# Transformer trunk with gated linear, sparse, memory attention and feed-forward layers

A Trainium2 kernel in Tile, and a series of changes to it. Each change is traced through the code, then its result is given.

The trunk keeps its activations and weights as high and low float32r parts made by `split_to` and `wget`, and its projections add three matmul products per block in PSUM. Weights stream through the tags `wraw`, `wh` and `wl`; `wget` converts them on the scalar and vector engines while the tensor engine works. Each attention layer also attends to a memory: `mem_kv` builds stacked keys and values from tiles of the right-side pool `memp`, then `mem_att` duplicates the queries by DMA, splits them and interleaves ten score and transpose steps with `fill()`, which advances generators of other projections. Semaphores and slots follow from tracked reads and writes; `behind` adds an edge that only fixes the order in the schedule.

## The inputs

The reference program's inputs, by name, type and shape:

~~~text
x: float32 [1, 512, 1024]
mem: float32 [1, 256, 1024]
norm_mix: float32 [2, 1024]
norm_mem: float32 [2, 1024]
w_mem_kv: float32 [2, 1024, 512]
w_out: float32 [2, 1024, 1024]
norm_ffn: float32 [2, 1024]
w_up: float32 [2, 1024, 5632]
conv_w: float32 [2, 3, 5632]
conv_b: float32 [2, 5632]
w_down: float32 [2, 2816, 1024]
gla_w_in: float32 [1, 1024, 2576]
gla_w_gate_up: float32 [1, 16, 384]
gla_b_gate: float32 [1, 384]
gla_out_norm: float32 [1, 192]
nsa_w_in: float32 [1, 1024, 1060]
kv_norm: float32 [1024]
w_kv_shared: float32 [1024, 1536]
cmp_pos: float32 [2, 32, 64]
cmp_w1: float32 [2, 2048, 128]
cmp_b1: float32 [2, 128]
cmp_w2: float32 [2, 128, 64]
cmp_b2: float32 [2, 64]
rel_bias: float32 [32, 12]
final_norm: float32 [1024]
~~~

## The kernel

This version passes the check below. Parts that the changes do not touch are left out, as marked.

~~~python
import math
from contextlib import ExitStack
import numpy as np
import concourse.bacc as bacc
import concourse.bass as bass
import concourse.tile as tile
from concourse import mybir
from concourse.bass_utils import run_bass_kernel_spmd
from concourse.masks import make_identity
F32 = mybir.dt.float32
FR = mybir.dt.float32r
AF = mybir.ActivationFunctionType
ALU = mybir.AluOpType
AX = mybir.AxisListType
S = 512
D = 1024
KC = 8
MEM = 256
FFN = 2816
NJ = FFN // 128
EPS = 1e-6
BIG = 1e30
GLA_H, DK, DV = 4, 96, 192
GKV, GMIX = 6, 1
V_GAIN = 0
V_TAP = 64
V_CMPB1 = V_TAP + 2 * 44 * 4
V_POS = V_CMPB1 + 2
V_CMPB2 = V_POS + 32
V_GON = V_CMPB2 + 1
V_N = V_GON + 6
def _blocks(w, cols, width=128):
    a = w[:, cols]
    if a.shape[1] < width:
        a = np.concatenate([a, np.zeros((a.shape[0], width - a.shape[1]), a.dtype)], axis=1)
    return a.reshape(-1, 128, width).transpose(1, 0, 2).reshape(128, -1)
# ... lines 37 to 39 left out
    def add(name, a):
        index.setdefault(name, []).append(len(chunks))
        chunks.append(a)
# ... lines 43 to 93 left out
def pack_vectors(i):
# ... lines 95 to 104 left out
    cols.append(np.tile(i["gla_out_norm"][0], 4).reshape(6, 128).T)
# ... lines 106 to 121 left out
    def bucket(d):
        d = np.maximum(d, 0)
        large = 16 + (np.log(np.maximum(d, 1) / 16.0) / math.log(8.0) * 16).astype(np.int64)
        return np.where(d < 16, d, np.minimum(large, 31))
    def onehot(d):
        oh = np.zeros((33, d.size), np.float32)
        oh[np.where(d < 0, 32, bucket(d)), np.arange(d.size)] = 1.0
        return oh
# ... lines 130 to 151 left out
class Trunk:
    def __init__(self, nc, tc, ctx, I, out, W):
        self.nc, self.tc, self.I, self.out, self.W = nc, tc, I, out, W
        P = lambda name, bufs, **kw: ctx.enter_context(tc.tile_pool(name=name, bufs=bufs, **kw))
# ... lines 156 to 165 left out
    def t(self, pool, shape, tag, dt=F32, bufs=None):
        self.n += 1
        kw = {} if bufs is None else {"bufs": bufs}
        name = f"{tag}_{self.n}"
        n = math.prod(shape[1:])
        if pool in (self.psum, self.dram, self.small) or n % 64 == 0:
            return pool.tile(shape, dt, tag=tag, name=name, **kw)
        flat = pool.tile([shape[0], (n + 63) // 64 * 64], dt, tag=tag, name=name, **kw)[:, :n]
        dims = "abcd"[:len(shape) - 1]
        return flat.rearrange(f"p ({' '.join(dims)}) -> p {' '.join(dims)}", **dict(zip(dims, shape[1:])))
    def ps(self, tag):
        return self.t(self.psum, [128, 512], tag, bufs={"acc": 2, "sc": 2, "pt": 2, "po": 2}[tag])
    def setup(self):
        nc, I = self.nc, self.I
        self.first = self.const.tile([128, 152], F32, tag="first", name="first")[:, 24:32]
# ... lines 181 to 185 left out
        def part(n, c):
            c = slice(512 * c, 512 * c + 512)
            nc.sync.dma_start(self.raw[n][:, c], I["wp"][self.W[("glak", "glaq")[n]][0]][:, c])
# ... lines 189 to 215 left out
    def behind(self, ins, first):
        self.tc.add_manual_dep(ins.ins, first.ins.name, mybir.DependencyInfo(mybir.DependencyClass.NoSync, mybir.DependencyReason.DATA),
                               reason="order")
    def gain(self, n, k):
        return (self.vec[:, 8 * n + k:8 * n + k + 1] if n else self.first[:, k:k + 1])
    def wload(self, i, cols=1024):
        raw = self.t(self.wraw, [128, 1024], "wraw")[:, :cols]
        self.nc.sync.dma_start(raw, self.I["wp"][i][:, :cols])
        return raw
    def wget(self, i, gain=None, ks=range(KC), cols=1024):
        nc = self.nc
        raw = self.wload(i, cols)
        wh = self.t(self.wsp, [128, 1024], "wh", FR)[:, :cols]
        wl = self.t(self.wsp, [128, 1024], "wl", FR)[:, :cols]
        if gain is not None and (gain == GKV or len(ks) == 2):
            n = 1024 // len(ks)
            for r, k in enumerate(ks):
                c = slice(n * r, n * r + n)
                self.split_to(wh[:, c], wl[:, c], raw[:, c], self.gain(gain, k))
            return wh, wl
        if gain is not None:
            a, n = 8 * gain + ks[0], len(ks)
            g = self.vec[:, a:a + n].unsqueeze(2).to_broadcast([128, n, 1024 // n])
            v = raw.rearrange("p (k c) -> p k c", k=n)
            self.behind(nc.gpsimd.tensor_tensor(out=v, in0=v, in1=g, op=ALU.mult), self.powed)
        self.made = nc.scalar.activation(wh, raw, AF.Copy)
        self.left = nc.vector.tensor_tensor(out=wl, in0=raw, in1=wh.bitcast(F32), op=ALU.subtract)
        return wh, wl
# ... lines 244 to 248 left out
    def split_to(self, hi, lo, src, scale=None):
        nc = self.nc
        if scale is None:
            self.made = nc.scalar.activation(hi, src, AF.Copy)
            self.left = nc.vector.tensor_tensor(out=lo, in0=src, in1=hi.bitcast(F32), op=ALU.subtract)
        else:
            self.made = nc.scalar.activation(hi, src, AF.Copy, scale=scale)
            self.left = nc.vector.scalar_tensor_tensor(out=lo, in0=src, scalar=scale, in1=hi.bitcast(F32), op0=ALU.mult, op1=ALU.subtract)
    def split_x(self, gain, ks=range(KC)):
        for k in ks:
            self.x[k] = self.split(self.h[k], self.xp, [128, S], "x", scale=None if gain is None else self.gain(gain, k))
    def projA(self, *a, **kw):
        for _ in self.stepsA(*a, **kw):
            pass
    def stepsA(self, ps, w, M=128, N=S, x=None, late=False, at=()):
# ... lines 264 to 266 left out
        if late:
            steps.sort(key=lambda t: t[1] is wl)
        at = dict(at)
        for n, (k, u, i) in enumerate(steps):
# ... lines 271 to 274 left out
    def projB(self, *a, **kw):
        for _ in self.stepsB(*a, **kw):
            pass
    def stepsB(self, name, first, rows, N, banks, x, gain=None):
        nc = self.nc
        for c in range(KC // rows):
            ks = range(rows * c, rows * c + rows)
            wh, wl = self.wget(self.W[name][first + c], gain, ks, rows * N)
            for r, k in enumerate(ks):
                xh, xl = x[k]
                a, b = wh[:, N * r:N * r + N], wl[:, N * r:N * r + N]
                for t, ps in enumerate(banks):
                    ts = slice(128 * t, 128 * t + 128)
                    for n, (s_, m_) in enumerate(((xh[:, ts], a), (xh[:, ts], b), (xl[:, ts], a))):
                        self.last = nc.tensor.matmul(ps[:, :N], s_, m_, start=k == 0 and n == 0, stop=k == KC - 1 and n == 2)
                    yield
    def sq_step(self, k, src, N, tag="", after=None):
        nc = self.nc
        if k == 0:
            self.sqacc = self.t(self.tmp if not tag else self.mpool, [128, N], "sqacc" + tag, bufs=1)
            ins = nc.scalar.activation(self.sqacc, src, AF.Square)
        else:
            sq = self.t(self.tmp if not tag else self.mpool, [128, N], "sq" + tag, bufs=2)
            ins = nc.scalar.activation(sq, src, AF.Square)
        if after is not None:
            self.behind(ins, after)
        if k:
            nc.vector.tensor_tensor(out=self.sqacc, in0=self.sqacc, in1=sq, op=ALU.add)
# ... lines 303 to 316 left out
    def rms_rows(self, N, tag, after=None, pb=None):
        pb = self.ps("pt") if pb is None else pb
        for t in range(N // 128):
            ins = self.nc.tensor.transpose(pb[:, 128 * t:128 * t + 128], self.rc[:, t:t + 1].to_broadcast([128, 128]), self.ident)
            if after is not None:
                self.behind(ins, after)
        self.rb = self.t(self.tmp if not tag else self.mpool, [128, N], "rb" + tag, bufs=1)
        self.nc.scalar.copy(self.rb, pb[:, :N])
    def rms_at(self, first, second, N=S, tag=""):
        return {first: lambda: self.rms_sums(N, tag), second: lambda: self.rms_rows(N, tag, self.last)}
    def residual(self, m, ps, gain, split=True):
        nc = self.nc
        nc.vector.tensor_tensor(out=self.h[m], in0=ps, in1=self.h[m], op=ALU.add)
        self.sq_step(m, self.h[m], S)
        if split:
            self.split_x(gain, [m])
    def dup(self, dst, src, lo, eng=None):
        for r in range(2):
            self.copied = (eng or self.nc.sync).dma_start(dst[64 * r:64 * r + 64], src[lo:lo + 64])
    def stack_k(self, dst, kd):
        nc = self.nc
        nc.scalar.activation(dst, kd, AF.Copy)
        return nc.vector.tensor_tensor(out=dst[64:], in0=kd[64:], in1=dst[64:].bitcast(F32), op=ALU.subtract)
    def stack_q(self, qf, pool, qpool, bufs=1, eng=None):
        out = []
        for hh in range(2):
            qd = self.t(qpool, [128, S], "qd", bufs=2)
            self.dup(qd, qf, 64 * hh, eng)
            out.append([self.t(pool, [128, S], f"Q{c}{hh}", FR, bufs=bufs) for c in "hl"])
            self.split_to(out[hh][0], out[hh][1], qd)
            if eng is not None:
                self.behind(self.left, self.evacuated)
        return out
    def project_q(self, w, rb, pool, bufs=1, tag="qf"):
        ps = self.ps("acc")
        self.projA(ps, w)
        qf = self.t(pool, [128, S], tag, bufs=bufs)
        self.evacuated = self.nc.vector.scalar_tensor_tensor(out=qf, in0=ps, scalar=-0.125, in1=rb, op0=ALU.mult, op1=ALU.mult)
        return qf
    def mem_kv(self, l, keep, banks="acc"):
        nc, I = self.nc, self.I
        mK = []
        with self.tc.tile_pool(name=f"memp{l}", bufs=2, side="right") as pool:
            mx = []
            self.mpool = pool
            for k in range(KC):
                mt = self.t(pool, [128, MEM], "mt", bufs=3)
                nc.sync.dma_start(mt, I["memT"][128 * k:128 * k + 128, :])
                self.sq_step(k, mt, MEM, "m")
                mh = self.t(pool, [128, MEM], f"mh{k}", FR, bufs=1)
                ml = self.t(pool, [128, MEM], f"ml{k}", FR, bufs=1)
                self.split_to(mh, ml, mt, self.gain(2 + l, k))
                mx.append((mh, ml))
            pk = [self.ps(banks) for _ in range(2)]
            self.projA(pk[0], self.wget(self.W[f"memk{l}"][0]), N=MEM, x=mx, at={12: lambda: self.rms_sums(MEM, "m")})
            w = self.wget(self.W[f"memk{l}"][1])
            if l == 0:
                self.behind(self.made, self.rowed)
            self.projA(pk[1], w, N=MEM, x=mx)
            mV = self.t(keep, [128, 2, MEM], "mV", bufs=1)
            pv = [self.ps("po") for _ in range(2)]
            values = self.stepsB(f"memv{l}", 0, 4, MEM, pv, mx)
            for _ in range(6):
                next(values)
            self.rms_rows(MEM, "m", self.last)
            rc, rb = self.rc, self.rb
            kfs = []
            for m in range(2):
                kfs.append(self.t(pool, [128, MEM], "mkf", bufs=2))
                nc.vector.tensor_tensor(out=kfs[m], in0=pk[m][:, :MEM], in1=rb, op=ALU.mult)
            for m in range(2):
                for hh in range(2):
                    kd = self.t(pool, [128, MEM], "mkd", bufs=1) if m and hh else self.t(pool, [128, MEM], "mt", bufs=3)
                    self.dup(kd, kfs[m], 64 * hh)
                    K = self.t(keep, [128, MEM], f"mK{2 * m + hh}", FR, bufs=1)
                    self.stack_k(K, kd)
                    mK.append(K)
            for _ in values:
                pass
            for t in range(2):
                nc.scalar.activation(mV[:, t, :], pv[t][:, :MEM], AF.Copy, scale=rc[:, t:t + 1])
        return mK, mV
    def mem_att(self, qfs, pool, mK, mV, mo, first, fill, qpool, eng=None):
        nc = self.nc
        Q, P, PT = {}, {}, {}
        def scores(m, qt):
            ts = slice(128 * qt, 128 * qt + 128)
            sc = self.ps("sc")
            for hh in range(2):
                for i in range(2):
                    nc.tensor.matmul(sc[:, MEM * hh:MEM * hh + MEM], Q[m][hh][i][:, ts], mK[2 * m + hh], start=i == 0, stop=i == 1)
            mn = self.t(self.small, [128, 2], "mmn")
            nc.vector.tensor_reduce(out=mn, in_=sc.rearrange("p (h k) -> p h k", h=2), op=ALU.min, axis=AX.X)
            p = P[m, qt] = self.t(pool, [128, 2, MEM], "mP", bufs=3)
            sm = self.t(self.small, [128, 2], "msm")
            for hh in range(2):
                nc.scalar.activation(p[:, hh, :], sc[:, MEM * hh:MEM * hh + MEM], AF.Exp, bias=mn[:, hh:hh + 1], scale=-1.0,
                                     accum_out=sm[:, hh:hh + 1])
            nc.vector.reciprocal(sm, sm)
            for hh in range(2):
                nc.vector.tensor_scalar_mul(p[:, hh, :], p[:, hh, :], sm[:, hh:hh + 1])
        def turn(m, qt, between=None):
            ts = slice(128 * qt, 128 * qt + 128)
            if qt == 0:
                PT[m] = [self.t(pool, [128, 2, S], f"mPT{hh}", bufs=1) for hh in range(2)]
            for hh in range(2):
                pt = self.ps("pt")
                for kt in range(2):
                    nc.tensor.transpose(pt[:, 128 * kt:128 * kt + 128], P[m, qt][:, hh, 128 * kt:128 * kt + 128], self.ident)
                eng = nc.vector.tensor_copy if hh else nc.scalar.copy
                ins = eng(PT[m][hh][:, :, ts], pt[:, :256].rearrange("p (k t) -> p k t", k=2))
                if between and hh == 0:
                    between(ins)
        def out(m):
            po = self.ps("pt")
            for kt in range(2):
                for hh in range(2):
                    g = 2 * m + hh
                    nc.tensor.matmul(po[64 * hh:64 * hh + 64, :], mV[:, kt, 64 * g:64 * g + 64], PT[m][hh][:, kt, :], start=kt == 0, stop=kt == 1)
            def parts(after=None):
                self.split_to(mo[m][0], mo[m][1], po)
                if after is not None:
                    self.behind(self.made, after)
            return parts
        Q[0] = self.stack_q(qfs[0], pool, qpool, eng=eng)
        first()
        for i in range(10):
            if i < 8:
                scores(*divmod(i, 4))
            if i == 3:
                Q[1] = self.stack_q(qfs[1], pool, qpool)
            between = out(0) if i == 6 else None
            if i >= 2:
                turn(*divmod(i - 2, 4), between)
            fill()
        out(1)()
    def gla_layer(self):
        nc, I, tc = self.nc, self.I, self.tc
        with ExitStack() as outer:
            pool = outer.enter_context(tc.tile_pool(name="gla", bufs=1))
            mo = [tuple(self.t(pool, [128, S], f"mo{m}{c}", FR) for c in "hl") for m in range(2)]
            qk = self.t(pool, [DK, 4, 2, 4, 128], "qk")
            la2 = self.t(pool, [128, 4, 2, 384], "la2", FR)
            lev = self.t(pool, [128, 512], "lev", FR)
            v = self.t(pool, [128, 4, 768], "v")
            gnh = self.t(pool, [128, 6], "gnh")
            with tc.tile_pool(name="glap", bufs=1) as pp:
                qps = [self.ps(tag) for tag in ("acc", "acc", "sc")]
                ws = [[self.t(self.wsp, [128, 1024], tag, FR) for tag in ("wh", "wl")] for _ in range(2)]
                first = []
                splits = []
                def chained():
                    for ins, n in ((self.made, 0), (self.left, 1)):
                        if splits:
                            self.behind(ins, splits[0][n])
                    splits[:] = [(self.made, self.left)]
                def row(k):
                    self.split_x(0, [k])
                    chained()
                def halfw(n, c):
                    c = slice(512 * c, 512 * c + 512)
                    self.split_to(ws[n][0][:, c], ws[n][1][:, c], self.raw[n][:, c])
                    chained()
                def begin(*parts):
                    for n, u, i, k in parts:
                        ins = nc.tensor.matmul(qps[n], ws[n][u][:, 128 * k:128 * k + 128], self.x[k][i], start=k + u + i == 0, stop=k == KC - 1 and i == 1)
                        if first:
                            self.behind(ins, first[0])
                        first[:] = [ins]
                H, L, Wl = (0, 0), (0, 1), (1, 0)
                A, B = ((lambda p, k, n=n: (n, *p, k)) for n in range(2))
# ... lines 488 to 503 left out
                for k in range(5, KC):
                    row(k)
                    begin(*(t(p, k) for p in (H, Wl, L) for t in (A, B)))
                self.sq_step(0, self.h[0], S, after=self.made)
                third = self.wget(self.W["glak"][1])
                nc.sync.dma_start(self.vec, I["vec"])
                for k in range(1, KC):
                    self.sq_step(k, self.h[k], S, after=self.made)
                def queries_keys(i, after=None, steps=()):
                    j, r = divmod(i, 2)
                    if i < 3:
                        qp = qps[i]
                    else:
                        qp = self.ps("acc")
                        yield from self.stepsA(qp, self.wget(self.W[("glak", "glaq")[r]][j]), at=steps)
                    sc = DK ** -0.5 if r else 1.0
                    for lo, hi, dst in ((0, DK, qk[:, :, r, j, :]), (DK, 128, qk[32 * j:32 * j + 32, :, r, 3, :])):
                        ins = nc.vector.scalar_tensor_tensor(out=dst, in0=qp[lo:hi].rearrange("p (c t) -> p c t", c=4), scalar=sc,
                                                             in1=rb[lo:hi].rearrange("p (c t) -> p c t", c=4), op0=ALU.mult, op1=ALU.mult)
                        if after is not None:
                            self.behind(ins, after)
                self.projA(qps[2], third, late=True)
                gup = self.t(pp, [128, 384], "gup")
# ... lines 527 to 549 left out
                def value(t):
                    return nc.scalar.activation(v[:, t, 512:], pv[t][:, :256], AF.Copy, scale=rc[:, t:t + 1])
                for t in range(4):
                    nc.vector.tensor_scalar_mul(lrT[:, t], pv[t][:, 256:272], rc[:, t:t + 1])
# ... lines 554 to 558 left out
                def rows():
                    pb = self.ps("po")
                    for t in range(4):
                        self.behind(nc.tensor.transpose(pb[:16, 128 * t:128 * t + 128], lrT[:, t], self.ident), self.last)
                    self.rowed = nc.scalar.activation(lrs[:16], pb[:16], AF.Copy)
                    for t in range(2, 4):
                        self.behind(value(t), self.rowed)
                    nc.vector.tensor_tensor(out=lrs[64:80], in0=pb[:16], in1=lrs[:16].bitcast(F32), op=ALU.subtract)
                def decay(c):
                    z = self.ps(("po", "po", "acc", "pt")[c])
                    for i, g in enumerate(gus):
                        self.behind(nc.tensor.matmul(z[:, :384], lrs[:97, 128 * c:128 * c + 128], g, start=i == 0, stop=i == 1), self.last)
                    nc.scalar.activation(la[:, c, :], z[:, :384], AF.Abs)
                    pz.append(z)
                at = {13 + 3 * c: lambda c=c: decay(c) for c in range(4)}
                at[4] = rows
                for _ in queries_keys(3, None, at):
# ... lines 576 to 581 left out
                def spread(b):
                    for r in range(2):
                        nc.sync.dma_start(lad[64 * r:64 * r + 64, :, b, :], la[64 * b:64 * b + 64])
                spread(0)
                def parts_of_decays():
                    for c in range(4):
                        self.behind(nc.scalar.activation(la2[:, c], lad[:, c], AF.Copy), self.made)
                        self.behind(nc.vector.tensor_tensor(out=la2[64:, c], in0=lad[64:, c], in1=la2[64:, c].bitcast(F32), op=ALU.subtract), self.left)
                        yield
                lds = parts_of_decays()
                with tc.tile_pool(name="memk0", bufs=1, side="right") as mk:
                    mK, mV = self.mem_kv(0, mk, "sc")
                    with tc.tile_pool(name="mema0", bufs=1, side="right") as mp:
                        w = self.wget(self.W["glamq"][0])
                        spread(1)
                        qfs = []
                        for m in range(2):
                            qfs.append(self.project_q(w, rb, self.tmp, bufs=2, tag="sq"))
                            if m == 0:
                                w = self.wget(self.W["glamq"][1])
                        def values():
                            pv = [self.ps("acc" if t < 2 else "po") for t in range(4)]
                            yield from self.stepsB("glav", 0, 2, 512, pv, self.x)
                            for t in range(4):
                                nc.scalar.activation(v[:, t, :512], pv[t], AF.Copy, scale=rc[:, t:t + 1])
                            for i in (4, 5):
                                yield from queries_keys(i)
                        vs = values()
                        upto = lambda n: lambda: [next(vs, None) for _ in range(n)]
                        calls = []
                        def fill():
                            calls.append(0)
                            if len(calls) > 3:
                                next(lds, None)
                            upto(6 if len(calls) < 5 else 9)()
                        self.mem_att(qfs, mp, mK, mV, mo, upto(8), fill, mp, nc.scalar)
                        for _ in vs:
                            pass
            with tc.tile_pool(name="glac", bufs=2) as cp:
                mask = self.t(cp, [128, 64, 7], "mask", bufs=1)
                nc.scalar.dma_start(mask, I["c_mask"].rearrange("p (a b) -> p a b", b=7))
                St = [self.t(cp, [DK, DV], f"S{h}", bufs=1) for h in range(4)]
                Cs = [self.t(cp, [128, 128], f"C{i}", bufs=1) for i in range(3)]
                for C in Cs:
                    nc.gpsimd.memset(C[64:, :64], 0.0)
                self.behind(nc.vector.tensor_scalar_mul(gnh, self.vec[:, V_GON:V_GON + 6], 0.5), self.left)
                sgT = [self.t(cp, [128, S], f"sg{f}", bufs=1) for f in range(6)]
                main = [None] * 6 + mo
                def gates():
                    for f in range(6):
                        wh, wl = self.wget(self.W["glag"][f])
                        ps = self.ps("acc")
                        for k in range(KC):
                            ws = slice(128 * k, 128 * k + 128)
# ... lines 636 to 644 left out
                        yield
                half = lambda n: slice(256 * n, 256 * n + 256)
                def gated(n, fs):
                    for f in fs:
# ... lines 649 to 653 left out
                def parts(n, fs):
                    for f in fs:
                        if main[f] is None:
                            main[f] = (self.t(self.xp, [128, S], "xh", FR), self.t(self.xp, [128, S], "xl", FR))
                        self.split_to(main[f][0][:, half(n)], main[f][1][:, half(n)], sgT[f][:, half(n)])
# ... lines 659 to 663 left out
                def products(c, E, x1, tot, hs):
                    n = hs.stop - hs.start
                    k_, q_ = qk[:, c, 0, hs], qk[:, c, 1, hs]
                    lo, hi = slice(0, 64), slice(64, 128)
                    mul = lambda out, a, b: nc.vector.tensor_tensor(out=out, in0=a, in1=b, op=ALU.mult)
                    for l in range(5, -1, -1):
                        h2 = 1 << l
# ... lines 671 to 685 left out
                def front(c, h, E, x1, tot):
                    pa = self.ps("pt")
                    for l in range(7):
                        for b in range(2):
# ... lines 690 to 692 left out
                            if behind:
                                tc.add_manual_dep(ins.ins, behind.pop().ins.name, mybir.DependencyInfo(mybir.DependencyClass.NoSync, mybir.DependencyReason.DATA),
# ... lines 695 to 698 left out
                    C = Cs[(4 * c + h) % 3]
# ... lines 700 to 702 left out
                    if c < 3:
                        nc.scalar.activation(E[:, 7, h, :64], E[:, 7, h, :64], AF.Copy, scale=tot[:, h, 1:2])
                    return C
                behind = []
                def both_backs(c, p, E, x1, tot, Cs_, ss):
                    hs = (2 * p, 2 * p + 1)
# ... lines 709 to 711 left out
                    if c < 3:
                        for po, h in zip(pos, hs):
                            nc.tensor.transpose(po[:, 384:384 + DK], E[:, 7, h, :], self.ident[:DK, :DK])
                        for po in pos:
                            kTs.append(self.t(cp, [128, DK], "kT"))
                            nc.scalar.copy(kTs[-1], po[:, 384:384 + DK])
                    for i, h in enumerate(hs):
# ... lines 719 to 721 left out
                    for i, h in enumerate(hs):
                        po = pos[i]
                        if c < 3:
                            behind[:] = [nc.tensor.matmul(po[:DK, DV:2 * DV], kTs[i], vv[i], start=True, stop=True)]
                            if c == 0:
                                nc.vector.tensor_copy(St[h], po[:DK, DV:2 * DV])
# ... lines 728 to 733 left out
                def norm(c, p, ss, pos):
                    for i in range(2):
                        h = 2 * p + i
                        nc.scalar.activation(v[:, c, DV * h:DV * h + DV], pos[i][:, :DV], AF.Copy, scale=ss[:, i:i + 1])
                out_w, out_ps = {}, {}
                def first_parts(m):
                    out_w[m] = self.wget(self.W["out0"][m])
                    out_ps[m] = self.ps("acc" if m < 2 else "sc")
                    yield from self.out_part(out_ps[m], out_w[m], main, (6, 7), True)
# ... lines 743 to 754 left out
                def norms():
                    while late:
                        norm(*late.pop())
# ... lines 758 to 770 left out
                for c in range(4):
# ... lines 772 to 777 left out
                    if more:
                        new = decayed()
                        E = new[0]
# ... lines 781 to 821 left out
    def out_part(self, ps, w, main, ks, start, cols=slice(0, S)):
        stop = cols.stop == S and not start
        for k in ks:
            o = slice(128 * k, 128 * k + 128)
            for i, (a, b) in enumerate(((w[0], main[k][0]), (w[1], main[k][0]), (w[0], main[k][1]))):
                self.nc.tensor.matmul(ps[:, cols], a[:, o], b[:, cols], start=start and i == 0 and k == ks[0], stop=stop and k == 5 and i == 2)
                yield
    def w_out(self, l, main, first=0, lead=3):
        ws, banks = {}, {}
        def part(m, ks, start):
            for _ in self.out_part(banks[m], ws[m], main, ks, start):
                pass
# ... lines 834 to 845 left out
    def ffn(self, l, last):
        nc = self.nc
        with self.tc.tile_pool(name=f"ffn{l}", bufs=2) as pool:
# ... lines 849 to 913 left out
        def turn(t, half):
            turned[t, half] = self.ps(banks[t, half])
            for k in range(4 * half, 4 * half + (2 if t == 3 and half else 4)):
                ins = nc.tensor.transpose(turned[t, half][:, 128 * (k % 4):128 * (k % 4) + 128], self.hg[k][:, tile(t)], self.ident)
                if last and half:
                    self.behind(ins, last[0])
        def mean(x, n, e):
            r = self.t(self.small, [128, n], f"rc{n}", bufs=4 if n == 3 else 2)
            nc.vector.tensor_scalar(r, x, 1.0 / D, e, op0=ALU.mult, op1=ALU.add)
            return r
# ... lines 924 to 1007 left out
    def nsa_layer(self):
        nc, I, tc = self.nc, self.I, self.tc
        with ExitStack() as outer:
            pool = outer.enter_context(tc.tile_pool(name="nsa", bufs=1))
            mo = [tuple(self.t(pool, [128, S], f"mo{m}{c}", FR) for c in "hl") for m in range(2)]
            K = [self.t(pool, [128, 2, S], f"K{g}", FR) for g in range(4)]
            V = self.t(pool, [128, 4, 8, 64], "V")
# ... lines 1015 to 1022 left out
            with tc.tile_pool(name="nsap", bufs=2) as pp:
                T = [self.t(pp, [128, 4, S], f"T{j}", bufs=1) for j in range(2)]
# ... lines 1025 to 1089 left out
                for j in range(2):
# ... lines 1091 to 1097 left out
                    TP = []
# ... lines 1099 to 1143 left out
            qp = outer.enter_context(tc.tile_pool(name="nsaq", bufs=1))
# ... lines 1145 to 1147 left out
            def pe(ins):
                if last:
                    tc.add_manual_dep(ins.ins, last[0].ins.name, mybir.DependencyInfo(mybir.DependencyClass.NoSync, mybir.DependencyReason.DATA),
# ... lines 1151 to 1167 left out
            def queries(a):
# ... lines 1169 to 1178 left out
                def parts(hh):
                    Qs[a].append([self.t(qp, [128, S], f"Q{c}{hh}", FR, bufs=1) for c in "hl"])
                    self.split_to(Qs[a][hh][0], Qs[a][hh][1], qd[hh])
                if a == 0:
                    yield
                    for hh in range(2):
                        self.behind(strip(hh), self.copied)
                    yield
                    parts(0)
# ... lines 1188 to 1194 left out
            def scores(s):
                a, qts = steps[s]
                for hh in range(2):
                    g = (a + 6 * hh) // 3
                    Q, st = Qs[a][hh], strips[a][hh]
                    f = self.t(self.small, [128, 2, 2], "ssm", bufs=6)
                    for j, qt in enumerate(qts):
                        n = 128 * (qt + 1)
                        ts = slice(128 * qt, 128 * qt + 128)
                        P = Ps[a, qt, hh] = self.t(wp, [128, 2, n], f"P{qt}", bufs=2)
                        bias = bass.AP(tensor=st.tensor, offset=st.offset + 383 + n, ap=[st.ap[0], [-1, n]])
                        mn = self.t(self.small, [128, 2], "smn", bufs=6)
                        for brs in ((0, 1),) if qt < 2 else ((0,), (1,)):
                            sc = self.ps("po" if brs == (1,) else "sc")
                            for i in range(2):
                                mm(sc[:, :n * len(brs)], Q[i][:, ts], K[g][:, brs[0]:brs[-1] + 1, :n], start=i == 0, stop=i == 1)
                            for br in brs:
                                nc.vector.tensor_tensor_reduce(out=P[:, br, :n], in0=sc[:, n * (br - brs[0]):n * (br - brs[0]) + n], in1=bias, scale=1.0, scalar=3e38,
                                                               op0=ALU.add, op1=ALU.min, accum_out=mn[:, br:br + 1])
                                nc.scalar.activation(P[:, br, :n], P[:, br, :n], AF.Exp, scale=-1.0, bias=mn[:, br:br + 1], accum_out=f[:, j, br:br + 1])
                            if qt == qts[1] and brs[-1]:
                                nc.vector.reciprocal(f, f)
                                gt = bass.AP(tensor=gates.tensor, offset=gates.offset + 36 * qts[0] + 18 * hh + 3 * a + 1,
                                             ap=[gates.ap[0], [36 * (qts[1] - qts[0]), 2], [1, 2]])
                                nc.gpsimd.tensor_tensor(out=f, in0=f, in1=gt, op=ALU.mult)
                                for i, t in enumerate(qts):
                                    P = Ps[a, t, hh]
                                    nc.gpsimd.tensor_tensor(out=P, in0=P, in1=f[:, i, :].unsqueeze(2).to_broadcast([128, 2, 128 * t + 128]), op=ALU.mult)
                            yield
            def compressed(a):
                qf = qfs_[a]
                pc = self.ps("sc")
                for n in range(4):
                    self.halves(pc[:, 64 * n:64 * n + 64], qf[:, 128 * (3 - n):128 * (4 - n)], kcT[:, a // 3], mm)
                Pc = self.t(wp, [128, 4, 2, 32], "Pc", bufs=1)
                nc.gpsimd.memset(Pc[:, :, :, 31:32], 1e-30)
                for hh in range(2):
                    st = strips[a][hh]
                    bias = bass.AP(tensor=st.tensor, offset=st.offset + 864, ap=[st.ap[0], [-128, 4], [-16, 31]])
                    nc.vector.tensor_tensor(out=Pc[:, :, hh, 0:31], in0=pc[:, :256].rearrange("p (n b k) -> p n b k", n=4, b=2)[:, :, hh, 0:31], in1=bias, op=ALU.add)
                Pv = Pc.rearrange("p n b k -> p (n b) k")
                mn = self.t(self.small, [128, 8], "cmn")
                nc.vector.tensor_reduce(out=mn, in_=Pv[:, :, 0:31], op=ALU.min, axis=AX.X)
                nc.vector.tensor_tensor(out=Pv[:, :, 0:31], in0=Pv[:, :, 0:31], in1=mn.unsqueeze(2).to_broadcast([128, 8, 31]), op=ALU.subtract)
                nc.scalar.activation(Pv[:, :, 0:31], Pv[:, :, 0:31], AF.Exp, scale=-1.0)
                yield
                nc.gpsimd.tensor_tensor(out=Pv[:, 6:8, :], in0=Pv[:, 6:8, :], in1=cmask.unsqueeze(1).to_broadcast([128, 2, 32]), op=ALU.mult)
                f = self.t(self.small, [128, 8], "cf")
                nc.vector.tensor_reduce(out=f, in_=Pv, op=ALU.add, axis=AX.X)
                nc.vector.reciprocal(f, f)
                g = bass.AP(tensor=gates.tensor, offset=gates.offset + 108 + 3 * a, ap=[gates.ap[0], [-36, 4], [18, 2]])
                nc.gpsimd.tensor_tensor(out=f.rearrange("p (n b) -> p n b", n=4), in0=f.rearrange("p (n b) -> p n b", n=4), in1=g, op=ALU.mult)
                nc.gpsimd.tensor_tensor(out=Pv, in0=Pv, in1=f.unsqueeze(2).to_broadcast([128, 8, 32]), op=ALU.mult)
                yield
                pt = self.ps("pt")
                for n in range(4):
                    tr(pt[:64, 128 * (3 - n):128 * (4 - n)], Pc[:, n, :, :], self.ident)
                nc.scalar.copy(PcTs[a % 2][:64], pt[:64, :])
                yield
            run = lambda g, n=1: [next(g, None) for _ in range(n)]
            with ExitStack() as ms:
                mk = ms.enter_context(tc.tile_pool(name="memk1", bufs=1, side="right"))
                mK, mV = self.mem_kv(1, mk)
                wp = outer.enter_context(tc.tile_pool(name="nsaw", bufs=1))
                mp = ms.enter_context(tc.tile_pool(name="mema1", bufs=1, side="right"))
                qfs = [self.project_q(self.wget(self.W["nsamq"][m], GMIX), rb, self.tmp, bufs=2, tag="sq") for m in range(2)]
                def values():
                    pv = [self.ps("acc" if t < 2 else "po") for t in range(4)]
                    yield from self.stepsB("nsav", 0, 2, 512, pv, self.x, GKV)
                    for t in range(4):
                        nc.scalar.activation(V[:, t], pv[t].rearrange("p (a d) -> p a d", d=64), AF.Copy, scale=rc[:, t:t + 1])
                def others():
                    gen = project(0)
                    for _ in range(8):
                        yield run(gen, 3)
                    q = queries(0)
                    for i, _ in enumerate(values()):
                        if i == 16:
                            run(q, 2)
                        if i == 24:
                            run(q)
                        yield
                    gen, first = project(1), scores(0)
                    run(c)
                    for i in range(8):
                        if i in (0, 1, 2, 4, 5, 6):
                            run(first)
                        if i == 3:
                            run(c)
                        yield run(gen, 3)
                c = compressed(0)
                vs = others()
                upto = lambda n: lambda: run(vs, n)
                self.mem_att(qfs, mp, mK, mV, mo, upto(8), upto(4), qp)
                for _ in vs:
                    pass
            main = [None] * 6 + mo
            with tc.tile_pool(name="nsac", bufs=2) as cp:
                o = [self.t(cp, [128, S], f"o{a}", bufs=1) for a in range(3)]
                PcTs = [self.t(cp, [128, S], f"PcT{i}", bufs=1) for i in range(2)]
                for PcT in PcTs:
                    nc.gpsimd.memset(PcT[64:], 0.0)
                turned = {}
                def weights_t(s):
                    a, qts = steps[s]
                    for hh in range(2):
                        for qt in qts:
                            n = 128 * (qt + 1)
                            P = Ps.pop((a, qt, hh))
                            PT = PTs[a, qt, hh] = self.t(cp, [128, 2, n], f"PT{qt}")
                            for brs in ((0, 1),) if qt < 2 else ((0,), (1,)):
                                pt = self.ps("pt" if brs != (1,) else "acc" if s < 8 else "sc" if s == 11 else "pt")
                                for j, br in enumerate(brs):
                                    for kt in range(qt + 1):
                                        tr(pt[:, n * j + 128 * kt:n * j + 128 * kt + 128], P[:, br, 128 * kt:128 * kt + 128], self.ident)
                                eng = nc.vector.tensor_copy if qt == 1 or qt == 3 and brs[0] else nc.scalar.copy
                                copied = eng(PT[:, brs[0]:brs[-1] + 1, :], pt[:, :n * len(brs)].rearrange("p (b k) -> p b k", b=len(brs)))
                                turned[eng == nc.scalar.copy] = copied
                                yield
                def values(s):
                    a, qts = steps[s]
                    if qts[0] == 0:
                        pos[a] = self.ps("po")
                    po = pos[a]
                    for qt in qts:
                        ts = slice(128 * qt, 128 * qt + 128)
                        T = [PTs.pop((a, qt, hh)) for hh in range(2)]
                        for hh in range(2):
                            mm(po[64 * hh:64 * hh + 64, ts], vcz[a // 3][:, hh, :], PcTs[a % 2][:, ts], start=True, stop=False)
                        for br in range(2):
                            for kt in range(qt + 1):
                                for hh in range(2):
                                    g = (a + 6 * hh) // 3
                                    mm(po[64 * hh:64 * hh + 64, ts], V[:, kt, 4 * br + g, :], T[hh][:, br, 128 * kt:128 * kt + 128],
                                       start=False, stop=br == 1 and kt == qt)
                        if qt == 2:
                            if a < 3:
                                nc.scalar.copy(o[a], po)
                            else:
                                main[a] = self.split(po, self.xp, [128, S], "x")
                    yield
                main = [None] * 6 + mo
                for s, (a, qts) in enumerate(steps):
                    ahead = scores(s + 1) if s < 11 else iter(())
# ... lines 1339 to 1361 left out
                    if 8 <= s < 11:
                        main[s - 8] = self.split(o[s - 8], self.xp, [128, S], "x")
                        self.behind(self.made, turned[True])
                        self.behind(self.left, turned[False])
                run(values(11))
            self.w_out(1, main)
# ... lines 1368 to 1375 left out
def build(arrays, index):
    nc = bacc.Bacc("TRN2", target_bir_lowering=False, num_devices=1)
    I = {n: nc.dram_tensor(f"in_{n}", a.shape, mybir.dt.from_np(a.dtype), kind="ExternalInput").ap() for n, a in arrays.items()}
    out = nc.dram_tensor("out", (S, D), F32, kind="ExternalOutput").ap()
# ... lines 1380 to 1388 left out
~~~

## The check

Each version is built for the chip and then run in the instruction-level simulator with its race detector on. The run must end, and the outputs must be finite and agree with the reference within bounds. A version can fail by a data race (a PSUM bank conflict among them), a semaphore race, a deadlock, NaN or inf, wrong values, a read of memory that it has not written, or a refusal by the build. The simulator fills memory that was never written with NaN and refuses most reads of bytes that still belong to an earlier tile. Tile gives a tile its slot at its first write; tiles of one tag take their slots in the order in which the code first writes them, while other ready work may be reordered; a deadlock over slots is found when the kernel is built.

## Change 1, to the kernel above

This one passes the check and is taken as given; some later changes start from it.

~~~diff
--- before.py
+++ after.py
@@ -335,7 +335,7 @@
             self.copied = (eng or self.nc.sync).dma_start(dst[64 * r:64 * r + 64], src[lo:lo + 64])
     def stack_k(self, dst, kd):
         nc = self.nc
-        nc.scalar.activation(dst, kd, AF.Copy)
+        self.made = nc.scalar.activation(dst, kd, AF.Copy)
         return nc.vector.tensor_tensor(out=dst[64:], in0=kd[64:], in1=dst[64:].bitcast(F32), op=ALU.subtract)
     def stack_q(self, qf, pool, qpool, bufs=1, eng=None):
         out = []
@@ -356,6 +356,7 @@
     def mem_kv(self, l, keep, banks="acc"):
         nc, I = self.nc, self.I
         mK = []
+        self.later = []
         with self.tc.tile_pool(name=f"memp{l}", bufs=2, side="right") as pool:
             mx = []
             self.mpool = pool
@@ -439,6 +440,9 @@
                     self.behind(self.made, after)
             return parts
         Q[0] = self.stack_q(qfs[0], pool, qpool, eng=eng)
+        if eng is not None:
+            for made, low in self.later:
+                self.behind(made, self.copied)
         first()
         for i in range(10):
             if i < 8:
~~~

## Change 2, on top of change 1

~~~diff
--- before.py
+++ after.py
@@ -337,10 +337,10 @@
         nc = self.nc
         self.made = nc.scalar.activation(dst, kd, AF.Copy)
         return nc.vector.tensor_tensor(out=dst[64:], in0=kd[64:], in1=dst[64:].bitcast(F32), op=ALU.subtract)
-    def stack_q(self, qf, pool, qpool, bufs=1, eng=None):
+    def stack_q(self, qf, pool, homes, bufs=1, eng=None):
         out = []
         for hh in range(2):
-            qd = self.t(qpool, [128, S], "qd", bufs=2)
+            qd = homes(hh)
             self.dup(qd, qf, 64 * hh, eng)
             out.append([self.t(pool, [128, S], f"Q{c}{hh}", FR, bufs=bufs) for c in "hl"])
             self.split_to(out[hh][0], out[hh][1], qd)
@@ -390,14 +390,16 @@
                     kd = self.t(pool, [128, MEM], "mkd", bufs=1) if m and hh else self.t(pool, [128, MEM], "mt", bufs=3)
                     self.dup(kd, kfs[m], 64 * hh)
                     K = self.t(keep, [128, MEM], f"mK{2 * m + hh}", FR, bufs=1)
-                    self.stack_k(K, kd)
+                    low = self.stack_k(K, kd)
+                    if m:
+                        self.later.append((self.made, low))
                     mK.append(K)
             for _ in values:
                 pass
             for t in range(2):
                 nc.scalar.activation(mV[:, t, :], pv[t][:, :MEM], AF.Copy, scale=rc[:, t:t + 1])
         return mK, mV
-    def mem_att(self, qfs, pool, mK, mV, mo, first, fill, qpool, eng=None):
+    def mem_att(self, qfs, pool, mK, mV, mo, first, fill, homes, eng=None):
         nc = self.nc
         Q, P, PT = {}, {}, {}
         def scores(m, qt):
@@ -439,7 +441,7 @@
                 if after is not None:
                     self.behind(self.made, after)
             return parts
-        Q[0] = self.stack_q(qfs[0], pool, qpool, eng=eng)
+        Q[0] = self.stack_q(qfs[0], pool, lambda hh: homes(0, hh), eng=eng)
         if eng is not None:
             for made, low in self.later:
                 self.behind(made, self.copied)
@@ -448,7 +450,7 @@
             if i < 8:
                 scores(*divmod(i, 4))
             if i == 3:
-                Q[1] = self.stack_q(qfs[1], pool, qpool)
+                Q[1] = self.stack_q(qfs[1], pool, lambda hh: homes(1, hh))
             between = out(0) if i == 6 else None
             if i >= 2:
                 turn(*divmod(i - 2, 4), between)
@@ -603,6 +605,8 @@
                             qfs.append(self.project_q(w, rb, self.tmp, bufs=2, tag="sq"))
                             if m == 0:
                                 w = self.wget(self.W["glamq"][1])
+                                for made, low in self.later:
+                                    self.behind(low, self.evacuated)
                         def values():
                             pv = [self.ps("acc" if t < 2 else "po") for t in range(4)]
                             yield from self.stepsB("glav", 0, 2, 512, pv, self.x)
@@ -618,7 +622,7 @@
                             if len(calls) > 3:
                                 next(lds, None)
                             upto(6 if len(calls) < 5 else 9)()
-                        self.mem_att(qfs, mp, mK, mV, mo, upto(8), fill, mp, nc.scalar)
+                        self.mem_att(qfs, mp, mK, mV, mo, upto(8), fill, lambda m, hh: v[:, 2 * m + hh, :512], nc.scalar)
                         for _ in vs:
                             pass
             with tc.tile_pool(name="glac", bufs=2) as cp:
@@ -1289,7 +1293,7 @@
                 c = compressed(0)
                 vs = others()
                 upto = lambda n: lambda: run(vs, n)
-                self.mem_att(qfs, mp, mK, mV, mo, upto(8), upto(4), qp)
+                self.mem_att(qfs, mp, mK, mV, mo, upto(8), upto(4), lambda m, hh: self.t(qp, [128, S], "qd", bufs=2))
                 for _ in vs:
                     pass
             main = [None] * 6 + mo
~~~

The change stages the first layer's duplicated queries in v rather than qd tiles, and orders the second head pair's stack_k activations after self.copied and subtractions after self.evacuated. Two things are to be checked: whether the DMA in self.copied can issue without waiting for those stack_k instructions to release memp tiles, and whether every split_to reads its part of v before values() writes v[:, t, :512].

`homes(0, hh)` returns `v[:, 0, :512]` and `v[:, 1, :512]`. `v` belongs to the outer `gla` pool, and `value(t)` writes only its columns from 512 on. The DMA in `self.copied` reads `qfs[0]`, a tile of `self.tmp` that `project_q` fills without reading `mK` or a `memp` tile. It needs no byte of `memp`. The held activations follow it, the subtractions follow them through `dst[64:]`, the `kd` tiles are released, and then the `Q` tiles of `mp` can take the space. The first `self.evacuated` already precedes `self.copied` through `qf`, so the other edge closes no circle.

`values()` writes `v[:, t, :512]` after `stepsB`: four chunks, two rows, four banks, 32 yields, hence on step 33. `first()` takes 8 steps and three `fill()` calls take 6 each, 26 in all, when `i == 3` traces the second `stack_q`; the next `fill()` reaches 32. Each `split_to` is traced before the write, so the tracked read-then-write dependency holds. Meanwhile `pv` holds `acc` and `po`, while `mem_att` uses only `sc` and `pt`.

Verdict: it passes the check.

Result: the version passed the check.

## Change 3, on top of change 1

~~~diff
--- before.py
+++ after.py
@@ -390,7 +390,9 @@
                     kd = self.t(pool, [128, MEM], "mkd", bufs=1) if m and hh else self.t(pool, [128, MEM], "mt", bufs=3)
                     self.dup(kd, kfs[m], 64 * hh)
                     K = self.t(keep, [128, MEM], f"mK{2 * m + hh}", FR, bufs=1)
-                    self.stack_k(K, kd)
+                    low = self.stack_k(K, kd)
+                    if m:
+                        self.later.append((self.made, low))
                     mK.append(K)
             for _ in values:
                 pass
@@ -603,6 +605,8 @@
                             qfs.append(self.project_q(w, rb, self.tmp, bufs=2, tag="sq"))
                             if m == 0:
                                 w = self.wget(self.W["glamq"][1])
+                                for made, low in self.later:
+                                    self.behind(low, self.evacuated)
                         def values():
                             pv = [self.ps("acc" if t < 2 else "po") for t in range(4)]
                             yield from self.stepsB("glav", 0, 2, 512, pv, self.x)
~~~

The change lists the second head pair's stack_k instructions in self.later, ordering their subtractions after the first self.evacuated and their activations after self.copied, with qd still taken from mp. Two things are to be checked: whether the qd DMAs can issue without needing bytes that those instructions' kd tiles still hold, and whether the first project_q can reach self.evacuated without waiting on the held subtractions.

`qd = self.t(qpool, [128, S], "qd", bufs=2)` takes its tiles from `mp`. `mp` opens with `side="right"` after `memp` has closed on that side, so it lies over the bytes of `memp`. The first tag of `memp` is `mt`, three slots of 1024 bytes per partition; the first of `mp` is `qd`, two slots of 2048, which cover all three where tags are laid out in that order. For `m == 1`, `hh == 0`, `kd` sits in an `mt` slot until its activation and subtraction have read it. Whichever `qd` it lies under, `self.copied`, the last DMA into the second `qd`, must wait, since tiles of one tag are first written in code order. That activation is itself behind `self.copied`. The circle is DMA, bytes, `kd`, activation, DMA.

The first `project_q` reads `glamq` weights and writes `qf` in `self.tmp`, so it reaches `self.evacuated`. The subtraction still needs `dst[64:]` from the stuck activation.

Without the second `qd` no score step finishes, and `next(lds)` places parts of `la2` behind splits that never come. Independent work runs on until `gates()` finds both `acc` slots held, with `wh` and `wraw` filling behind it: a deadlock.

Verdict: it deadlocks.

Result: the version deadlocked.

~~~text
DeadlockException: Deadlock detected!
Tile acc_338_1641 (needed by I-1642, InstMatmult from kernel.py::646) is waiting for a slot of tag 'acc' of pool 'psum' (bufs=2); all of that tag's slots are held by acc_295_1400, acc_317_1532.
Tile wh_404_2032 (needed by I-2034, InstActivation from kernel.py::241) is waiting for a slot of tag 'wh' of pool 'wsp' (bufs=3); all of that tag's slots are held by wh_336_1637, wh_358_1773, wh_379_1884.
Tile wraw_459_2318 (needed by I-2319, InstDMACopy from kernel.py::223) is waiting for a slot of tag 'wraw' of pool 'wraw' (bufs=3); all of that tag's slots are held by wraw_403_2030, wraw_434_2166, wraw_438_2179.
If the tiles on a line above must be live at the same time, raise bufs= for their tag or give some of them another tag.
  line 1393, in kernel: nc = build(arrays, index)
[cut]
~~~

## Change 4, on top of change 2

~~~diff
--- before.py
+++ after.py
@@ -390,9 +390,7 @@
                     kd = self.t(pool, [128, MEM], "mkd", bufs=1) if m and hh else self.t(pool, [128, MEM], "mt", bufs=3)
                     self.dup(kd, kfs[m], 64 * hh)
                     K = self.t(keep, [128, MEM], f"mK{2 * m + hh}", FR, bufs=1)
-                    low = self.stack_k(K, kd)
-                    if m:
-                        self.later.append((self.made, low))
+                    self.stack_k(K, kd)
                     mK.append(K)
             for _ in values:
                 pass
~~~

The change stops mem_kv from adding stack_k instructions to self.later, so the loops over it have no entries, while the first layer's query copies stay staged in v. Two things are to be checked: whether the stack_k instructions, the reuse of memp's space by mp and the staging DMAs can be scheduled without those orderings, and whether values() writes v[:, t, :512] only after split_to has read each staged copy.

`self.later = []` now stays empty, so both loops make zero trips and the `stack_k` instructions carry only data dependencies. The activation reads `kd` after two `dup` DMAs from `kfs[m]`, and the subtraction reads `kd` and the `dst[64:]` just written. `kfs` comes from `pk` and `rb`, so no query is awaited. The four `kd` tiles fit three `mt` slots and one `mkd` slot. When they and the other tiles of `memp` have been read, its space is released and the `Q` tiles of `mp` may use its bytes. The staging DMAs read `qfs` and write `v`, which lie in neither pool. The chain runs one way, from `memp` to `mp`.

`Q[0]` uses `v` rows 0 and 1 before `first()`; `Q[1]` uses rows 2 and 3 at `i == 3`, ahead of that trip's `fill()`. By then 8 + 3 × 6 = 26 steps of `values()` are traced, and its 32 `stepsB` yields put the first write of `v[:, t, :512]` on step 33, at `i == 4`. Every read precedes its write in the code, and the tracked dependency keeps that order. For its slots `Q[1]` waits for the scores of `Q[0]`, which use `sc`, while `pv` holds `acc` and `po`.

Verdict: it passes the check.

Result: the version passed the check.

## Change 5, on top of change 1

~~~diff
--- before.py
+++ after.py
@@ -335,7 +335,7 @@
             self.copied = (eng or self.nc.sync).dma_start(dst[64 * r:64 * r + 64], src[lo:lo + 64])
     def stack_k(self, dst, kd):
         nc = self.nc
-        self.made = nc.scalar.activation(dst, kd, AF.Copy)
+        nc.scalar.activation(dst, kd, AF.Copy)
         return nc.vector.tensor_tensor(out=dst[64:], in0=kd[64:], in1=dst[64:].bitcast(F32), op=ALU.subtract)
     def stack_q(self, qf, pool, qpool, bufs=1, eng=None):
         out = []
@@ -390,7 +390,9 @@
                     kd = self.t(pool, [128, MEM], "mkd", bufs=1) if m and hh else self.t(pool, [128, MEM], "mt", bufs=3)
                     self.dup(kd, kfs[m], 64 * hh)
                     K = self.t(keep, [128, MEM], f"mK{2 * m + hh}", FR, bufs=1)
-                    self.stack_k(K, kd)
+                    low = self.stack_k(K, kd)
+                    if m:
+                        self.later.append((self.made, low))
                     mK.append(K)
             for _ in values:
                 pass
~~~

The change stops stack_k from storing its activation in self.made and has mem_kv append self.made with the returned subtraction to self.later for the second head pair. Two things are to be checked: whether the self.made in each pair is the activation meant to be ordered after self.copied, and whether the DMA in self.copied can issue without depending on any activation that mem_att's loop places behind it.

`stack_k` now issues `nc.scalar.activation(dst, kd, AF.Copy)` without storing it. The last line to set `self.made` before the four calls is in `wget`, entered when `next(values)` first ran: `self.made = nc.scalar.activation(wh, raw, AF.Copy)`, the split of `memv` chunk 0. `rms_rows` and `dup` do not set it, and six steps of an eight-step chunk do not reach the second `wget`. Both pairs appended for `m == 1` therefore name a weight split, not a `stack_k` activation.

`self.copied` is the last `dup` of `stack_q` on `qfs[0]`. It reads `qfs[0]`, which `project_q` computes from the `wh` of `glamq` chunk 0. Tiles of tag `wh` are first written in code order: `memv` 0, `memv` 1, `glamq` 0. So the `glamq` 0 split waits for the `memv` 0 split, that waits for `self.copied`, `self.copied` waits for `qfs[0]`, and `qfs[0]` waits for the `glamq` 0 split. The circle is closed.

The three `raw` tiles of these chunks are never fully read and keep their `wraw` slots. The DMA in `wload` for `glamq` 1 waits for one that never comes free, and the build stops.

Verdict: it deadlocks.

Result: the version deadlocked.

~~~text
DeadlockException: Deadlock detected!
Tile wraw_163_812 (needed by I-813, InstDMACopy from kernel.py::223) is waiting for a slot of tag 'wraw' of pool 'wraw' (bufs=3); all of that tag's slots are held by wraw_140_678, wraw_155_741, wraw_158_777.
If the tiles on a line above must be live at the same time, raise bufs= for their tag or give some of them another tag.
  line 1391, in kernel: nc = build(arrays, index)
  line 1386, in build: with tile.TileContext(nc) as tc, ExitStack() as ctx:
~~~
